# A change to a kernel

A Trainium2 kernel in raw Bass. Each change is traced through the code before it is run; then its result is given, and at the end why.

## The inputs

From the reference program:

~~~python
D_MODEL = 1024
BATCH = 1
SEQ = 1024
DEPTH = 1
CHUNK = 64
MIX_WIDTH = D_MODEL
CONV_WIDTH = MIX_WIDTH // 2
CONV_KERNEL = 31
HGRN_WIDTH = MIX_WIDTH - CONV_WIDTH
HGRN_HEAD_DIM = 128
HGRN_HEADS = HGRN_WIDTH // HGRN_HEAD_DIM
IN_WIDTH = 2 * CONV_WIDTH + 4 * HGRN_WIDTH
D_FF = -(-8 * D_MODEL // (3 * 256)) * 256
N_MOD = 6
EPS = 1e-6
kernel_name = "hymba_conformer_hgrn2_adaln_block"
_drawn_inputs = setup_inputs
def setup_inputs(seed: int = 0) -> dict:
    key = jax.random.key(seed)
    ks = jax.random.split(key, 20)
    nrm = lambda k, shape, s: jax.random.normal(k, shape, jnp.float32) * s
    gain = lambda k, shape: 1.0 + nrm(k, shape, 0.05)
    return {
        "x": nrm(ks[0], (BATCH, SEQ, D_MODEL), 1.0),
        "c": nrm(ks[1], (BATCH, D_MODEL), 1.0),
        "w_ada": nrm(ks[2], (DEPTH, D_MODEL, N_MOD * D_MODEL), D_MODEL ** -0.5),
        "b_ada": nrm(ks[3], (DEPTH, N_MOD * D_MODEL), 0.02),
        "g_pre_mix": gain(ks[4], (DEPTH, D_MODEL)),
        "g_post_mix": gain(ks[5], (DEPTH, D_MODEL)),
        "w_in": nrm(ks[6], (DEPTH, D_MODEL, IN_WIDTH), D_MODEL ** -0.5),
        "conv_w": nrm(ks[7], (DEPTH, CONV_KERNEL, CONV_WIDTH), CONV_KERNEL ** -0.5),
        "conv_b": nrm(ks[8], (DEPTH, CONV_WIDTH), 0.02),
        "conv_ln_g": gain(ks[9], (DEPTH, CONV_WIDTH)),
        "conv_ln_b": nrm(ks[10], (DEPTH, CONV_WIDTH), 0.02),
        "hgrn_lower_bounds": nrm(ks[11], (DEPTH, HGRN_WIDTH), 0.1),
        "hgrn_norm_g": gain(ks[12], (DEPTH, HGRN_HEAD_DIM)),
        "w_out": nrm(ks[13], (DEPTH, MIX_WIDTH, D_MODEL), MIX_WIDTH ** -0.5),
        "g_pre_ffn": gain(ks[14], (DEPTH, D_MODEL)),
        "g_post_ffn": gain(ks[15], (DEPTH, D_MODEL)),
        "w_ffn_in": nrm(ks[16], (DEPTH, D_MODEL, 2 * D_FF), D_MODEL ** -0.5),
        "w_ffn_out": nrm(ks[17], (DEPTH, D_FF, D_MODEL), D_FF ** -0.5),
    }
def setup_inputs(seed=0):
    import zlib
    import numpy as np
    out = dict(_drawn_inputs(seed))
    spreads = {}
    factors = {'conv_b': 6.503, 'conv_ln_g': 2.985, 'conv_ln_b': 8.0, 'hgrn_norm_g': 3.073}
    for name, (base, spread) in spreads.items():
        noise = np.random.default_rng([zlib.crc32(name.encode()), seed]).standard_normal(out[name].shape)
        drawn = base * np.exp(spread * noise) if base else spread * noise
        out[name] = __import__('jax').numpy.asarray(drawn.astype(out[name].dtype))
    for name, factor in factors.items():
        out[name] = (out[name] * factor).astype(out[name].dtype)
    return out
~~~

## The kernel

This version passes the check below. Parts that the changes do not touch are left out, as marked.

~~~python
from contextlib import ExitStack
import concourse.bass as bass
from concourse import mybir
F32 = mybir.dt.float32
F32R = mybir.dt.float32r
BF16 = mybir.dt.bfloat16
I32 = mybir.dt.int32
ALU = mybir.AluOpType
ACT = mybir.ActivationFunctionType
AX_X = mybir.AxisListType.X
ds = bass.ds
P = 128
D = 1024
S = 1024
KT = D // P
TT = S // P
HALF = 512
CHUNK = 64
TAPS = 31
HEADS = 4
CT = 4
FFT = 22
FB = FFT // 2
D_FF = FFT * P
EPS = 1e-6
HALVES = [1, 2, 4, 8, 16, 32, 64]
RAW = 2
WS = 3
N_IN = 6 * 4
N_OUT = KT
N_FFN = 3 * FFT
N_CHUNKS = N_IN + N_OUT + N_FFN
ROW_C, ROW_GPRE1, ROW_GPOST1, ROW_GPRE2, ROW_GPOST2 = 0, 8, 16, 24, 32
ROW_BADA, ROW_CB, ROW_LNG, ROW_LNB, ROW_LB, ROW_NG, ROWS = 40, 88, 92, 96, 100, 104, 105
CONV_KINDS = (("gate", 4), ("val", 0), ("i", 16), ("f", 12), ("q", 8))
CHUNKS = [(kind, t, base + t) for t in range(4) for kind, base in CONV_KINDS] + [("og", t, 20 + t) for t in range(4)]
SLOTS = ["VT", "VT", "M", "DIAG", "DIAG"] + ["S"] * 7 + ["KDT", "KDT", "C", "C", "O", "O", "OT", "OT"]
ACT_SLOTS = ("VT", "KDT", "O", "OT")
PLACES = [0, 1, 2, 4, 5, 7, 10, 13, 16, 19, 22, 25, 27, 28, 30, 31, 33, 34, 38, 39]
PLACES_LAST = [0, 0, 1, 3, 4, 6, 8, 9, 11, 13, 14, 16, 18, 19, 20, 21, 24, 25, 30, 31]
U_AT = 16
ADA_OPS = [(), (), (0, 1), (2, 3, 4), (5, 6, 7)]
TAPS_BEHIND = [0] * 17 + [1] * 9 + [2, 2, 2, 2, 2, 2, 2, 2, 3, 3, 3, 2, 2, 2]
TAPS_LEFT = [3, 3, 2, 2] + [1] * 12
TAPS_LEFT_LAST = [2] * 10 + [1, 1]
VEC_LOADS = 12
CREDIT = 1
LN_DVE = 3 * CT
class Tally:
    def __init__(self, eng, sem):
        self.eng, self.sem, self.n = eng, sem, 0
    def done(self, instruction):
        instruction.then_inc(self.sem, 1)
        self.n += 1
    def wait(self, behind=0):
        self.eng.wait_ge(self.sem, self.n - behind)
# ... lines 57 to 61 left out
def slot_count(kinds, n):
    return sum(SLOTS[m] in kinds for m in range(n))
A_HEAD = slot_count(ACT_SLOTS, len(SLOTS))
D_HEAD = len(SLOTS) - A_HEAD
def build(nc, t_in, out):
    x_d = t_in["x"].rearrange("a (i p) d -> (a p) i d", p=P)
    out_d = out.rearrange("a (i p) d -> (a p) i d", p=P)
    w_ada_d = t_in["w_ada"].rearrange("l (kt p) n -> (l p) kt n", p=P)
# ... lines 70 to 74 left out
    with ctx:
        def sem(name):
            return ctx.enter_context(nc.semaphore(name))
        def group(specs):
            made = []
            with ExitStack() as place:
                for name, shape, dt in specs:
                    made.append(place.enter_context(nc.sbuf_tensor(name, shape, dt)))
            return made
        def keep(name, shape, dt=F32):
            return ctx.enter_context(nc.sbuf_tensor(name, shape, dt))
        ident = keep("ident", [P, P])
        ones = keep("ones", [P, P])
        masks = keep("masks", [P, len(HALVES), P // 2])
        rows_a = keep("rows_a", [ROWS, P])
        rows_b = keep("rows_b", [TAPS * CT, P])
        vec = keep("vec", [P, ROWS])
        conv_w_col = keep("conv_w_col", [P, TAPS * CT])
        mod = keep("mod", [P, 48])
        cond = keep("cond", [P, KT])
        gs = keep("gs", [P, 2, KT])
        gg = keep("gg", [P, 2, KT])
        lb_tmp = keep("lb_tmp", [P, 4, HEADS])
        one_less_lb = keep("one_less_lb", [P, HEADS])
        ss = keep("ss", [P, 4, TT])
        rs = keep("rs", [P, 4, TT])
        ggb = keep("ggb", [P, D])
        raw = keep("raw", [P, RAW, D])
        w_hi = keep("w_hi", [P, WS, D], F32R)
        w_lo = keep("w_lo", [P, WS, D], F32R)
        ada0, = group([("ada0", [P, KT, 2 * D], F32)])
        ha_hi = keep("ha_hi", [P, 4, S], F32R)
        ha_lo = keep("ha_lo", [P, 4, S], F32R)
        hb_hi = keep("hb_hi", [P, 4, S], F32R)
        hb_lo = keep("hb_lo", [P, 4, S], F32R)
        x0, acc0, full0 = group([("x0", [P, TT, D], F32), ("acc0", [P, 2 * D], F32), ("full0", [P, 2, HALF], F32)])
        qk, f, tt, vt, v, pmat, kdt, state, on, ot, y4, og, ada, acc, sg, u = group([
            ("qk", [P, 2, S], F32), ("f", [P, S], F32), ("tt", [P, S], F32), ("vt", [P, S], F32),
            ("v", [P, TT, P], F32), ("pmat", [P, TT, P], F32), ("kdt", [P, TT, P], F32), ("state", [P, TT, P], F32),
# ... lines 114 to 125 left out
        pair = [ctx.enter_context(nc.psum_tensor(f"pair{i}", [P, S], F32)) for i in range(4)]
        def bank(i):
            return pair[i // 2][:, (i % 2) * HALF:(i % 2 + 1) * HALF]
        consts_ready = sem("consts_ready")
        vec_loaded = sem("vec_loaded")
        vec_turned = sem("vec_turned")
        vec_ready = sem("vec_ready")
        cond_ready = sem("cond_ready")
        x_loaded = [sem(f"x_loaded{i}") for i in range(4)]
        x1_loaded = [sem(f"x1_loaded{i}") for i in range(4)]
        ada0_loaded = [sem(f"ada0_loaded{i}") for i in range(KT)]
        ada0_used = sem("ada0_used")
        mod0_summed = sem("mod0_summed")
        mod_ready = sem("mod_ready")
        ss_ready = sem("ss_ready")
        xs_ready = sem("xs_ready")
        turned = sem("turned")
        full_ready = sem("full_ready")
        full_act = sem("full_act")
        hi_ready = sem("hi_ready")
        h_ready = sem("h_ready")
        raw_loaded = [sem(f"raw_loaded{i}") for i in range(RAW)]
        w_split = sem("w_split")
        w_used = sem("w_used")
# ... lines 150 to 197 left out
        def slot_bank(n):
            return bank(6 + n % 2)
        def chunk_freed(g):
            kind, t, _ = CHUNKS[g]
            if kind == "val":
                return u_evac, t + 1
            return chunk_evac, sum(k != "val" for k, _, _ in CHUNKS[:g + 1])
# ... lines 205 to 213 left out
        OUT_K = [4, 5, 6, 0, 1, 2, 3, 7]
        def turn_group(g):
            return g % KT, g // KT
        def out_pair(i):
            return pair[i + 2 if i < 2 else i % 2]
        def modulated(call, g):
            return full_act if g % 2 else full_ready, 8 * call + g // 2 + 1
        passed = sem("passed")
        loop_hi = sem("loop_hi")
        def apart(eng, *waits):
            for s_, n in waits:
                eng.wait_ge(s_, n)
            eng.sem_inc(passed, 1)
        block = ctx.enter_context(nc.Block())
        @block.sync
        def _(sp):
            a = lambda t, n: t.rearrange("l (r c) -> (l r) c", c=P)
            for row, name, n in ((ROW_C, "c", 8), (ROW_GPRE1, "g_pre_mix", 8), (ROW_GPOST1, "g_post_mix", 8),
                                 (ROW_GPRE2, "g_pre_ffn", 8), (ROW_GPOST2, "g_post_ffn", 8),
                                 (ROW_BADA, "b_ada", 48), (ROW_CB, "conv_b", 4), (ROW_LNG, "conv_ln_g", 4),
                                 (ROW_LNB, "conv_ln_b", 4), (ROW_LB, "hgrn_lower_bounds", 4),
                                 (ROW_NG, "hgrn_norm_g", 1)):
                sp.dma_start(rows_a[row:row + n, :], a(t_in[name], n)).then_inc(vec_loaded, 16)
            sp.dma_start(rows_b[:, :], t_in["conv_w"].rearrange("l j (t c) -> (l j t) c", c=P)).then_inc(vec_loaded, 16)
            for kt in range(2, KT):
                sp.dma_start(ada0[:, kt, :], w_ada_d[:, kt, 0:2 * D]).then_inc(ada0_loaded[kt], 16)
            for i in range(4):
                sp.dma_start(x0[:, 2 * i:2 * i + 2, :], x_d[:, 2 * i:2 * i + 2, :]).then_inc(x_loaded[i], 16)
            def load(g, src, ready):
                if ready is not None:
                    apart(sp, (w_split, ready))
                sp.dma_start(raw[:, g % RAW, :] if src.shape[1] != KT else
                             raw[:, g % RAW, :].rearrange("p (kt c) -> p kt c", kt=KT), src
                             ).then_inc(raw_loaded[g % RAW], 16)
            def load_chunk(g):
                ready = g - 1 if g >= RAW else None
                if g < N_IN:
                    base = CHUNKS[g][2]
                    load(g, w_in_d[:, :, base * P:(base + 1) * P], ready)
                else:
                    n = g - N_IN
                    load(g, w_out_d[:, OUT_K[n]:OUT_K[n] + 1, :], ready)
            def load_ada(n):
                if n >= 32:
                    return
                if n >= 2:
                    if (n - 2) % KT == 0:
                        sp.wait_ge(ada_product, n - 1)
                    else:
                        sp.wait_ge(ada_added, added(n - 2))
                t, j = divmod(n, KT)
                sp.dma_start(ada[:, n % 2, :], w_ada_d[:, j, (t + 2) * D:(t + 3) * D]).then_inc(ada_loaded[n % 2], 16)
            for g in range(RAW):
                load_chunk(g)
            load_ada(0)
            load_ada(1)
            for g in range(RAW, 4):
                load_chunk(g)
            for g in range(N_IN):
                if g + 4 < N_IN + WS:
                    load_chunk(g + 4)
# ... lines 275 to 296 left out
            for i in range(TT):
                if i < TT - 1:
                    sp.wait_ge(tail_done, TT + i + 1)
                else:
                    sp.wait_ge(last_done, 1)
                sp.dma_start(out_d[:, i, :], x1[:, i, :]).then_inc(out_stored, 16)
            sp.wait_ge(out_stored, 16 * TT)
        @block.gpsimd
        def _(pool):
            me = Tally(pool, pool_self)
            me.done(pool.memset(ident[:, :], 0.0))
            pool.memset(ones[:, :], 1.0).then_inc(consts_ready, 1)
            me.done(pool.memset(masks[:, :, :], 1.0))
            me.wait()
            pool.affine_select(out=ident[:, :], in_=ident[:, :], compare_op=ALU.not_equal, fill=1.0, base=0,
                               pattern=[[-1, P]], channel_multiplier=1).then_inc(consts_ready, 1)
            for n, half in enumerate(HALVES):
                blocks = P // (2 * half)
                m = masks[:, n, :].rearrange("s (b c) -> s b c", c=half)
                me.done(pool.affine_select(out=m, in_=m, compare_op=ALU.is_ge, fill=0.0, base=0,
                                           pattern=[[-2 * half, blocks], [0, half]], channel_multiplier=1))
                me.wait()
                me.done(pool.affine_select(out=m, in_=m, compare_op=ALU.is_ge, fill=0.0, base=half - 1,
                                           pattern=[[2 * half, blocks], [0, half]], channel_multiplier=-1))
            me.wait()
            pool.sem_inc(consts_ready, 1)
            def split(j, loads, free, to=None, after_ring=False):
                apart(pool, (raw_loaded[j % RAW], loads), *([(w_used, free)] if free is not None else []),
                      *([(ring_free, 1)] if after_ring else []))
                hi, lo = to if to is not None else (w_hi[:, j % WS, :], w_lo[:, j % WS, :])
                src = raw[:, j % RAW, :]
                me.done(pool.tensor_copy(hi, src))
                me.wait()
                pool.tensor_tensor(lo, src, hi, ALU.subtract).then_inc(w_split, 1)
            def low(g):
# ... lines 332 to 334 left out
            def split_at(g):
                split(g, 16 * (g // RAW + 1), None if g < WS else g - WS + 1)
            def add_ada(n):
                pool.wait_ge(ada_product, n + 1)
                if n % KT > 1:
                    pool.wait_ge(ada_added, added(n) - 1)
                pool.tensor_tensor(acc[:, :], acc[:, :], ada[:, n % 2, :], ALU.add).then_inc(ada_added, 1)
            def mix_head(t):
                pool.wait_ge(act_slots, A_HEAD * (t + 1))
                pool.wait_ge(*chunk_freed(20 + t))
                pool.tensor_tensor(ot[:, t, :], ot[:, t, :], og[:, :], ALU.mult).then_inc(mix_ready, 1)
            for g in range(WS):
                split_at(g)
            pool.wait_ge(h_ready, 16)
            pool.memset(pmat[:, :, :], 0.0).then_inc(p_clear, 1)
            for g in range(N_IN):
                if g > 20:
# ... lines 352 to 393 left out
        def _(act):
            me = Tally(act, act_self)
            def root_mean_square(src, junk, col, which, count):
                me.done(act.activation(junk, src, ACT.Square, accum_out=ss[:, which, col:col + 1]))
                me.wait()
                return act.activation(rs[:, which, col:col + 1], ss[:, which, col:col + 1], ACT.Sqrt,
                                      scale=1.0 / count, bias=EPS)
            for kt in range(2):
                act.dma_start(ada0[:, kt, :], w_ada_d[:, kt, 0:2 * D]).then_inc(ada0_loaded[kt], 16)
            act.wait_ge(vec_ready, 2)
            act.activation(cond[:, :], vec[:, ROW_C:ROW_C + KT], ACT.Silu).then_inc(cond_ready, 1)
            act.activation(lb_tmp[:, 1, :], lb_tmp[:, 0, :], ACT.Exp).then_inc(cond_ready, 1)
            def hi_parts(call, full, groups):
                for g in groups:
                    kt, half = turn_group(g)
                    if g % 2:
                        act.wait_ge(turned, 16 * call + g + 1)
                        if g > 1:
                            act.wait_ge(h_ready, 16 * call + g - 1)
                        act.activation(full[:, 1, :], bank(4 * call + g % 4), ACT.Identity, scale=gs[:, call, kt:kt + 1],
                                       bias=mod[:, 24 * call + kt:24 * call + kt + 1]).then_inc(full_act, 1)
                    act.wait_ge(*modulated(call, g))
                    dst = (ha_hi if kt < 4 else hb_hi)[:, kt % 4, half * HALF:(half + 1) * HALF]
                    act.activation(dst, full[:, g % 2, :], ACT.Copy).then_inc(hi_ready, 1)
            for i in range(TT):
                act.wait_ge(x_loaded[i // 2], 16)
                root_mean_square(x0[:, i, :], pair[2][:, :], i, 0, D).then_inc(ss_ready, 1)
            hi_parts(0, full0, range(16))
            act.wait_ge(vec_ready, 3)
            def high(g):
                act.wait_ge(raw_loaded[g % RAW], 16 * (g // RAW + 1))
                act.wait_ge(w_used, g - WS + 1)
                act.activation(w_hi[:, g % WS, :], raw[:, g % RAW, :], ACT.Copy).then_inc(hi_done, 1)
            def evacuate(g):
                kind, t, _ = CHUNKS[g]
                src = pair[g % 2][:, :]
                if kind == "val":
                    return
                act.wait_ge(w_used, g + 1)
                if kind == "gate":
                    if t:
                        act.wait_ge(u_evac, t)
                    act.activation(sg[:, :], src, ACT.Sigmoid).then_inc(chunk_evac, 1)
                elif kind == "i":
                    if t:
                        act.wait_ge(*slot_done(t - 1, 1))
                    act.activation(vt[:, :], src, ACT.Copy).then_inc(chunk_evac, 1)
                elif kind == "f":
                    if t:
                        act.wait_ge(*slot_done(t - 1, 13))
                        act.wait_ge(level, 8 * t)
                    me.done(act.activation(f[:, :], src, ACT.Sigmoid))
                    act.activation(qk[:, 1, :], src, ACT.Sigmoid, scale=-1.0).then_inc(chunk_evac, 1)
                    me.wait()
                    act.activation(f[:, :], f[:, :], ACT.Identity, scale=one_less_lb[:, t:t + 1],
                                   bias=lb_tmp[:, 2, t:t + 1]).then_inc(fk_ready, 1)
                    act.wait_ge(*chunk_freed(g))
                    act.activation(qk[:, 1, :], qk[:, 1, :], ACT.Copy, scale=one_less_lb[:, t:t + 1]
                                   ).then_inc(fk_ready, 1)
                elif kind == "q":
                    if t:
                        act.wait_ge(*slot_done(t - 1, 17))
                    act.activation(qk[:, 0, :], src, ACT.Silu).then_inc(chunk_evac, 1)
                else:
                    if t:
                        act.wait_ge(mix_ready, t)
                    act.activation(og[:, :], src, ACT.Silu).then_inc(chunk_evac, 1)
# ... lines 461 to 504 left out
            def ln_step(piece):
# ... lines 506 to 511 left out
                if piece == 28:
                    act.wait_ge(ln_pe, 2)
                    act.activation(ln_rs[:, :], pair[2][:, :], ACT.Ln, scale=1.0 / (CT * P), bias=EPS).then_inc(ln_act, 1)
                    act.wait_ge(ln_act, CT + 1)
                    act.activation(ln_rs[:, :], ln_rs[:, :], ACT.Exp, scale=-0.5).then_inc(ln_act, 1)
            act.wait_ge(h_ready, 16)
            for period in range(5):
                for piece in range(40 if period < 4 else 32):
                    c, k = divmod(piece, KT)
                    g = 5 * period + c
                    if k == 0:
                        if g:
                            evacuate(g - 1)
                        if WS <= g + 2 < N_IN:
                            high(g + 2)
                    if period and piece == (U_AT if period < 4 else 12):
# ... lines 528 to 593 left out
        def _(dve):
            me = Tally(dve, dve_self)
            dve.sem_inc(y_added, CREDIT)
            dve.wait_ge(vec_turned, 1)
            dve.tensor_copy(vec[:, :], pair[3][:, 0:ROWS]).then_inc(vec_ready, 1)
            me.done(dve.tensor_copy(conv_w_col[:, :], pair[3][:, P:P + TAPS * CT]))
            dve.wait_ge(vec_ready, 1)
            lbv = vec[:, ROW_LB:ROW_LB + HEADS]
            dve.tensor_tensor(lb_tmp[:, 0, :], lbv, lbv, ALU.subtract).then_inc(vec_ready, 1)
            dve.wait_ge(cond_ready, 2)
            me.done(dve.reciprocal(lb_tmp[:, 2, :], lb_tmp[:, 1, :]))
            me.wait()
            me.done(dve.tensor_tensor(lb_tmp[:, 3, :], lb_tmp[:, 1, :], lb_tmp[:, 2, :], ALU.mult))
            me.wait()
            me.done(dve.tensor_tensor(lb_tmp[:, 2, :], lb_tmp[:, 3, :], lb_tmp[:, 3, :], ALU.subtract))
            me.wait()
            dve.tensor_scalar(one_less_lb[:, :], lb_tmp[:, 2, :], -1.0, 1.0, ALU.mult, ALU.add).then_inc(vec_ready, 1)
            def normalise(dst, src, col, which):
                me.done(dve.reciprocal(rs[:, which, col:col + 1], rs[:, which, col:col + 1]))
                me.wait()
                return dve.tensor_scalar(dst, src, rs[:, which, col:col + 1], None, ALU.mult)
            for kt in range(KT):
                dve.wait_ge(ada0_loaded[kt], 16)
                if kt == 0:
                    dve.wait_ge(cond_ready, 1)
                    i_ = dve.tensor_scalar(acc0[:, :], ada0[:, 0, :], cond[:, 0:1], None, ALU.mult)
                else:
                    dve.wait_ge(ada0_used, kt)
                    i_ = dve.scalar_tensor_tensor(out=acc0[:, :], in0=ada0[:, kt, :], scalar=cond[:, kt:kt + 1],
                                                  in1=acc0[:, :], op0=ALU.mult, op1=ALU.add)
                i_.then_inc(ada0_used, 1)
            for i in range(TT):
                dve.wait_ge(ss_ready, i + 1)
                normalise(x0[:, i, :], x0[:, i, :], i, 0).then_inc(xs_ready, 1)
            dve.wait_ge(mod0_summed, 1)
            me.done(dve.tensor_tensor(mod[:, 0:16], pair[3][:, 256:272], vec[:, ROW_BADA:ROW_BADA + 16], ALU.add))
            me.wait()
            dve.scalar_tensor_tensor(out=gs[:, 0, :], in0=mod[:, 8:16], scalar=1.0,
                                     in1=vec[:, ROW_GPRE1:ROW_GPRE1 + KT], op0=ALU.add, op1=ALU.mult).then_inc(mod_ready, 1)
            dve.wait_ge(mod_ready, 1)
            def modulate(call, full, groups):
                def lo(g):
                    kt, half = turn_group(g)
                    dve.wait_ge(hi_ready, 16 * call + g + 1)
                    cols = slice(half * HALF, (half + 1) * HALF)
                    hi = (ha_hi if kt < 4 else hb_hi)[:, kt % 4, cols]
                    dve.tensor_tensor((ha_lo if kt < 4 else hb_lo)[:, kt % 4, cols], full[:, g % 2, :], hi,
                                      ALU.subtract).then_inc(h_ready, 1)
                for g in groups:
                    kt, half = turn_group(g)
                    if g % 2 == 0:
                        dve.wait_ge(turned, 16 * call + g + 1)
                        if g >= 2:
                            dve.wait_ge(h_ready, 16 * call + g - 1)
                        dve.tensor_scalar(full[:, 0, :], bank(4 * call + g % 4), gs[:, call, kt:kt + 1],
                                          mod[:, 24 * call + kt:24 * call + kt + 1], ALU.mult, ALU.add
                                          ).then_inc(full_ready, 1)
                    if g > groups[0]:
                        lo(g - 1)
                lo(groups[-1])
            modulate(0, full0, range(16))
            dve.wait_ge(h_ready, 16)
            me.done(dve.memset(u[:, 0:TAPS - 1], 0.0))
            me.wait()
            dve.wait_ge(consts_ready, 3)
            dve.wait_ge(p_clear, 1)
            def gated(t):
                dve.wait_ge(*chunk_freed(5 * t))
                dve.wait_ge(w_used, 5 * t + 2)
                if t:
                    dve.wait_ge(tap_done, 2 * TAPS * t)
                dve.tensor_tensor(u[:, TAPS - 1:], sg[:, :], pair[(5 * t + 1) % 2][:, :], ALU.mult).then_inc(u_evac, 1)
# ... lines 666 to 680 left out
            def taps(period, piece):
                behind = sum(TAPS_BEHIND)
                if period < 4 and piece > U_AT:
                    base, table, at = 2 * TAPS * period, TAPS_BEHIND, piece
                else:
                    table = TAPS_LEFT if period < 4 else TAPS_LEFT_LAST
                    if period == 0 or piece >= len(table):
                        return
                    base, at = 2 * TAPS * (period - 1) + behind, piece
                for n in range(base + sum(table[:at]), base + sum(table[:at + 1])):
                    tap(n)
# ... lines 692 to 755 left out
            def add_square(t):
                dve.wait_ge(ln_act, t + 1)
                if t > 1:
                    dve.wait_ge(ln_added, CT + t - 2)
                dve.tensor_tensor(ln_f[:, 1, :], ln_sq[:, 0, :] if t == 1 else ln_f[:, 1, :], ln_sq[:, t % 2, :], ALU.add
                                  ).then_inc(ln_added, 1)
# ... lines 762 to 772 left out
                if 22 <= piece < 25:
                    add_square(piece - 21)
            for period in range(5):
                for piece in range(40 if period < 4 else 32):
                    if period < 4 and piece == U_AT:
                        gated(period)
                    taps(period, piece)
# ... lines 780 to 882 left out
            me.done(dve.reciprocal(rs[:, 1, i:i + 1], rs[:, 1, i:i + 1]))
            me.wait()
            dve.scalar_tensor_tensor(out=x1[:, i, :], in0=tail_tmp[:, i % 2, :], scalar=rs[:, 1, i:i + 1],
                                     in1=x1[:, i, :], op0=ALU.mult, op1=ALU.add).then_inc(last_done, 1)
        @block.tensor
        def _(pe):
            pe.wait_ge(consts_ready, 2)
            pe.wait_ge(vec_loaded, 16 * VEC_LOADS)
            pe.transpose(pair[3][:, 0:ROWS], rows_a[:, :], ident[0:ROWS, 0:ROWS])
            pe.transpose(pair[3][:, P:P + TAPS * CT], rows_b[:, :], ident[0:TAPS * CT, 0:TAPS * CT]).then_inc(vec_turned, 1)
            def column_sums(src, dst, tiles):
                for n in range(tiles):
                    i_ = pe.matmul(dst[:, n:n + 1], src[:, n * P:(n + 1) * P], ones[:, 0:1], start=True, stop=True)
                return i_
            pe.wait_ge(ada0_used, KT)
            pe.wait_ge(vec_ready, 2)
            column_sums(acc0, pair[3][:, 256:272], 16).then_inc(mod0_summed, 1)
            def turn_tiles(call, src, groups):
                for g in groups:
                    kt, half = turn_group(g)
                    if g >= 4:
                        pe.wait_ge(*modulated(call, g - 4))
                    for i in range(4):
                        tile = 4 * half + i
                        pe.wait_ge(xs_ready, TT * call + tile + 1)
                        i_ = pe.transpose(bank(4 * call + g % 4)[:, i * P:(i + 1) * P],
                                          src[:, tile % src.shape[1], kt * P:(kt + 1) * P], ident[:, :])
                    i_.then_inc(turned, 1)
            turn_tiles(0, x0, range(16))
            def split_product(dst, slot, w_cols, x_hi, x_lo, first, last):
                wh, wl = w_hi[:, slot, w_cols], w_lo[:, slot, w_cols]
                steps = [(wh, x_hi), (wh, x_lo), (wl, x_hi)]
                for s_, (w, x) in enumerate(steps):
                    for half in range(2):
                        cols = slice(half * HALF, (half + 1) * HALF)
                        i_ = pe.matmul(dst[:, cols], w, x[:, cols], start=first and s_ == 0, stop=last and s_ == 2)
                return i_
# ... lines 920 to 971 left out
            def channel_sums(dst, src):
                for half in range(2):
                    cols = slice(half * HALF, (half + 1) * HALF)
                    i_ = pe.matmul(dst[:, cols], ones[:, :], src[:, cols], start=True, stop=True)
                i_.then_inc(ln_pe, 1)
            def ln_step(piece):
                if piece == 16:
                    pe.wait_ge(ln_added, CT - 1)
                    channel_sums(pair[2], ln_f[:, 0, :])
                if piece == 26:
                    pe.wait_ge(ln_added, 2 * (CT - 1))
                    pe.wait_ge(ln_dve, CT)
                    channel_sums(pair[2], ln_f[:, 1, :])
            pe.wait_ge(h_ready, 16)
            for period in range(5):
                for piece in range(40 if period < 4 else 32):
                    c, kt = divmod(piece, KT)
                    g = 5 * period + c
                    if kt == 0:
                        pe.wait_ge(w_split, g + 1)
                        if g >= 2:
                            pe.wait_ge(*chunk_freed(g - 2))
# ... lines 994 to 1024 left out
                    i_ = token_product(out_pair(i), hi[:, kt % 4, tokens], lo[:, kt % 4, tokens], wh, wl,
                                       n == 0, n == N_OUT - 1)
                return i_
            pe.wait_ge(mod_ready, 4)
            pe.wait_ge(*bank_freed(3, 19))
            gg_rows(0, pair[3])
            pe.wait_ge(*chunk_freed(N_IN - 2))
            out_tile(2, range(WS))
            pe.wait_ge(*chunk_freed(N_IN - 1))
            out_tile(3, range(WS))
            pe.wait_ge(ln_act, CT + 1)
            out_tile(0, range(WS))
            pe.wait_ge(ggb_ready, 1)
# ... lines 1038 to 1103 left out
_SHAPES = [("x", (1, S, D)), ("c", (1, D)), ("w_ada", (1, D, 6 * D)), ("b_ada", (1, 6 * D)), ("g_pre_mix", (1, D)),
# ... lines 1105 to 1108 left out
def kernel(**inputs):
# ... lines 1110 to 1113 left out
    arrays, t_in = {}, {}
    for name, shape in _SHAPES:
# ... lines 1116 to 1118 left out
        t_in[name] = nc.dram_tensor(f"in_{name}", a.shape, mybir.dt.from_np(a.dtype), kind="ExternalInput").ap()
    out = nc.dram_tensor("out", (1, S, D), F32, kind="ExternalOutput").ap()
# ... lines 1121 to 1124 left out
~~~

## The check

Each version is built for the chip and then run in the instruction-level simulator with its race detector on. The run must end, and the outputs must be finite and agree with the reference within bounds. A version can fail by a data race, a semaphore race, a deadlock, NaN or inf, wrong values, a read of memory that it has not written, or a refusal by the build. The simulator fills memory that was never written with NaN and refuses most reads of bytes that still belong to an earlier tile.

## Change 1, to the kernel above

~~~diff
--- before.py
+++ after.py
@@ -43,7 +43,7 @@
 TAPS_BEHIND = [0] * 17 + [1] * 9 + [2, 2, 2, 2, 2, 2, 2, 2, 3, 3, 3, 2, 2, 2]
 TAPS_LEFT = [3, 3, 2, 2] + [1] * 12
 TAPS_LEFT_LAST = [2] * 10 + [1, 1]
-VEC_LOADS = 12
+VEC_LOADS = 11
 CREDIT = 1
 LN_DVE = 3 * CT
 class Tally:
@@ -99,15 +99,17 @@
         ss = keep("ss", [P, 4, TT])
         rs = keep("rs", [P, 4, TT])
         ggb = keep("ggb", [P, D])
+        full0 = ggb[:, :].rearrange("p (s n) -> p s n", s=2)
+        acc0 = keep("acc0", [P, 2, 2, 2 * P])
+        scale_bias = keep("scale_bias", [P, KT])
         raw = keep("raw", [P, RAW, D])
         w_hi = keep("w_hi", [P, WS, D], F32R)
         w_lo = keep("w_lo", [P, WS, D], F32R)
-        ada0, = group([("ada0", [P, KT, 2 * D], F32)])
         ha_hi = keep("ha_hi", [P, 4, S], F32R)
         ha_lo = keep("ha_lo", [P, 4, S], F32R)
         hb_hi = keep("hb_hi", [P, 4, S], F32R)
         hb_lo = keep("hb_lo", [P, 4, S], F32R)
-        x0, acc0, full0 = group([("x0", [P, TT, D], F32), ("acc0", [P, 2 * D], F32), ("full0", [P, 2, HALF], F32)])
+        x0, ada0 = group([("x0", [P, TT, D], F32), ("ada0", [P, KT, KT, 2, P], F32)])
         qk, f, tt, vt, v, pmat, kdt, state, on, ot, y4, og, ada, acc, sg, u = group([
             ("qk", [P, 2, S], F32), ("f", [P, S], F32), ("tt", [P, S], F32), ("vt", [P, S], F32),
             ("v", [P, TT, P], F32), ("pmat", [P, TT, P], F32), ("kdt", [P, TT, P], F32), ("state", [P, TT, P], F32),
@@ -127,6 +129,8 @@
         def bank(i):
             return pair[i // 2][:, (i % 2) * HALF:(i % 2 + 1) * HALF]
         consts_ready = sem("consts_ready")
+        c_loaded = sem("c_loaded")
+        c_turned = sem("c_turned")
         vec_loaded = sem("vec_loaded")
         vec_turned = sem("vec_turned")
         vec_ready = sem("vec_ready")
@@ -134,7 +138,9 @@
         x_loaded = [sem(f"x_loaded{i}") for i in range(4)]
         x1_loaded = [sem(f"x1_loaded{i}") for i in range(4)]
         ada0_loaded = [sem(f"ada0_loaded{i}") for i in range(KT)]
-        ada0_used = sem("ada0_used")
+        acc_ready = sem("acc_ready")
+        full0_ready = sem("full0_ready")
+        mod0_ready = sem("mod0_ready")
         mod0_summed = sem("mod0_summed")
         mod_ready = sem("mod_ready")
         ss_ready = sem("ss_ready")
@@ -217,7 +223,9 @@
         def out_pair(i):
             return pair[i + 2 if i < 2 else i % 2]
         def modulated(call, g):
-            return full_act if g % 2 else full_ready, 8 * call + g // 2 + 1
+            return full_act if g % 2 else full_ready, 8 * (call - 1) + g // 2 + 1
+        def group_bank(g):
+            return bank(4 + g % 4)
         passed = sem("passed")
         loop_hi = sem("loop_hi")
         def apart(eng, *waits):
@@ -227,18 +235,6 @@
         block = ctx.enter_context(nc.Block())
         @block.sync
         def _(sp):
-            a = lambda t, n: t.rearrange("l (r c) -> (l r) c", c=P)
-            for row, name, n in ((ROW_C, "c", 8), (ROW_GPRE1, "g_pre_mix", 8), (ROW_GPOST1, "g_post_mix", 8),
-                                 (ROW_GPRE2, "g_pre_ffn", 8), (ROW_GPOST2, "g_post_ffn", 8),
-                                 (ROW_BADA, "b_ada", 48), (ROW_CB, "conv_b", 4), (ROW_LNG, "conv_ln_g", 4),
-                                 (ROW_LNB, "conv_ln_b", 4), (ROW_LB, "hgrn_lower_bounds", 4),
-                                 (ROW_NG, "hgrn_norm_g", 1)):
-                sp.dma_start(rows_a[row:row + n, :], a(t_in[name], n)).then_inc(vec_loaded, 16)
-            sp.dma_start(rows_b[:, :], t_in["conv_w"].rearrange("l j (t c) -> (l j t) c", c=P)).then_inc(vec_loaded, 16)
-            for kt in range(2, KT):
-                sp.dma_start(ada0[:, kt, :], w_ada_d[:, kt, 0:2 * D]).then_inc(ada0_loaded[kt], 16)
-            for i in range(4):
-                sp.dma_start(x0[:, 2 * i:2 * i + 2, :], x_d[:, 2 * i:2 * i + 2, :]).then_inc(x_loaded[i], 16)
             def load(g, src, ready):
                 if ready is not None:
                     apart(sp, (w_split, ready))
@@ -265,10 +261,17 @@
                 sp.dma_start(ada[:, n % 2, :], w_ada_d[:, j, (t + 2) * D:(t + 3) * D]).then_inc(ada_loaded[n % 2], 16)
             for g in range(RAW):
                 load_chunk(g)
+            for i in range(4):
+                sp.dma_start(x0[:, 2 * i:2 * i + 2, :], x_d[:, 2 * i:2 * i + 2, :]).then_inc(x_loaded[i], 16)
+            columns = w_ada_d[:, :, 0:2 * D].rearrange("p j (s n) -> p j s n", s=2)
+            for kt in range(KT):
+                for s_ in range(2):
+                    sp.dma_start(ada0[:, kt, :, s_, :], columns[:, :, s_, kt * P:(kt + 1) * P]).then_inc(ada0_loaded[kt], 16)
+            for g in range(RAW, 4):
+                load_chunk(g)
+            sp.wait_ge(h_ready, 16)
             load_ada(0)
             load_ada(1)
-            for g in range(RAW, 4):
-                load_chunk(g)
             for g in range(N_IN):
                 if g + 4 < N_IN + WS:
                     load_chunk(g + 4)
@@ -306,20 +309,9 @@
             me = Tally(pool, pool_self)
             me.done(pool.memset(ident[:, :], 0.0))
             pool.memset(ones[:, :], 1.0).then_inc(consts_ready, 1)
-            me.done(pool.memset(masks[:, :, :], 1.0))
             me.wait()
             pool.affine_select(out=ident[:, :], in_=ident[:, :], compare_op=ALU.not_equal, fill=1.0, base=0,
                                pattern=[[-1, P]], channel_multiplier=1).then_inc(consts_ready, 1)
-            for n, half in enumerate(HALVES):
-                blocks = P // (2 * half)
-                m = masks[:, n, :].rearrange("s (b c) -> s b c", c=half)
-                me.done(pool.affine_select(out=m, in_=m, compare_op=ALU.is_ge, fill=0.0, base=0,
-                                           pattern=[[-2 * half, blocks], [0, half]], channel_multiplier=1))
-                me.wait()
-                me.done(pool.affine_select(out=m, in_=m, compare_op=ALU.is_ge, fill=0.0, base=half - 1,
-                                           pattern=[[2 * half, blocks], [0, half]], channel_multiplier=-1))
-            me.wait()
-            pool.sem_inc(consts_ready, 1)
             def split(j, loads, free, to=None, after_ring=False):
                 apart(pool, (raw_loaded[j % RAW], loads), *([(w_used, free)] if free is not None else []),
                       *([(ring_free, 1)] if after_ring else []))
@@ -343,8 +335,21 @@
                 pool.wait_ge(act_slots, A_HEAD * (t + 1))
                 pool.wait_ge(*chunk_freed(20 + t))
                 pool.tensor_tensor(ot[:, t, :], ot[:, t, :], og[:, :], ALU.mult).then_inc(mix_ready, 1)
-            for g in range(WS):
+            for g in range(2):
                 split_at(g)
+            me.done(pool.memset(masks[:, :, :], 1.0))
+            me.wait()
+            for n, half in enumerate(HALVES):
+                blocks = P // (2 * half)
+                m = masks[:, n, :].rearrange("s (b c) -> s b c", c=half)
+                me.done(pool.affine_select(out=m, in_=m, compare_op=ALU.is_ge, fill=0.0, base=0,
+                                           pattern=[[-2 * half, blocks], [0, half]], channel_multiplier=1))
+                me.wait()
+                me.done(pool.affine_select(out=m, in_=m, compare_op=ALU.is_ge, fill=0.0, base=half - 1,
+                                           pattern=[[2 * half, blocks], [0, half]], channel_multiplier=-1))
+            me.wait()
+            pool.sem_inc(consts_ready, 1)
+            split_at(2)
             pool.wait_ge(h_ready, 16)
             pool.memset(pmat[:, :, :], 0.0).then_inc(p_clear, 1)
             for g in range(N_IN):
@@ -398,11 +403,17 @@
                 me.wait()
                 return act.activation(rs[:, which, col:col + 1], ss[:, which, col:col + 1], ACT.Sqrt,
                                       scale=1.0 / count, bias=EPS)
-            for kt in range(2):
-                act.dma_start(ada0[:, kt, :], w_ada_d[:, kt, 0:2 * D]).then_inc(ada0_loaded[kt], 16)
-            act.wait_ge(vec_ready, 2)
-            act.activation(cond[:, :], vec[:, ROW_C:ROW_C + KT], ACT.Silu).then_inc(cond_ready, 1)
-            act.activation(lb_tmp[:, 1, :], lb_tmp[:, 0, :], ACT.Exp).then_inc(cond_ready, 1)
+            a = lambda t, n: t.rearrange("l (r c) -> (l r) c", c=P)
+            act.dma_start(rows_a[ROW_C:ROW_C + KT, :], a(t_in["c"], KT)).then_inc(c_loaded, 16)
+            for row, name, n in ((ROW_BADA, "b_ada", 48), (ROW_GPRE1, "g_pre_mix", 8), (ROW_GPOST1, "g_post_mix", 8),
+                                 (ROW_GPRE2, "g_pre_ffn", 8), (ROW_GPOST2, "g_post_ffn", 8),
+                                 (ROW_CB, "conv_b", 4), (ROW_LNG, "conv_ln_g", 4),
+                                 (ROW_LNB, "conv_ln_b", 4), (ROW_LB, "hgrn_lower_bounds", 4),
+                                 (ROW_NG, "hgrn_norm_g", 1)):
+                act.dma_start(rows_a[row:row + n, :], a(t_in[name], n)).then_inc(vec_loaded, 16)
+            act.dma_start(rows_b[:, :], t_in["conv_w"].rearrange("l j (t c) -> (l j t) c", c=P)).then_inc(vec_loaded, 16)
+            act.wait_ge(c_turned, 1)
+            act.activation(cond[:, :], pair[3][:, 256:256 + KT], ACT.Silu).then_inc(cond_ready, 1)
             def hi_parts(call, full, groups):
                 for g in groups:
                     kt, half = turn_group(g)
@@ -418,7 +429,20 @@
             for i in range(TT):
                 act.wait_ge(x_loaded[i // 2], 16)
                 root_mean_square(x0[:, i, :], pair[2][:, :], i, 0, D).then_inc(ss_ready, 1)
-            hi_parts(0, full0, range(16))
+            for kt in range(KT):
+                for half in range(2):
+                    g = 2 * kt + half
+                    act.wait_ge(turned, g + 1)
+                    if g >= 2:
+                        act.wait_ge(h_ready, g - 1)
+                    act.activation(full0[:, half, :], group_bank(g), ACT.Identity, scale=gs[:, 0, kt:kt + 1],
+                                   bias=mod[:, kt:kt + 1]).then_inc(full0_ready, 1)
+                for half in range(2):
+                    act.wait_ge(full0_ready, 2 * kt + half + 1)
+                    dst = (ha_hi if kt < 4 else hb_hi)[:, kt % 4, half * HALF:(half + 1) * HALF]
+                    act.activation(dst, full0[:, half, :], ACT.Copy).then_inc(hi_ready, 1)
+            act.wait_ge(vec_ready, 2)
+            act.activation(lb_tmp[:, 1, :], lb_tmp[:, 0, :], ACT.Exp).then_inc(cond_ready, 1)
             act.wait_ge(vec_ready, 3)
             def high(g):
                 act.wait_ge(raw_loaded[g % RAW], 16 * (g // RAW + 1))
@@ -515,13 +539,14 @@
                     act.wait_ge(ln_act, CT + 1)
                     act.activation(ln_rs[:, :], ln_rs[:, :], ACT.Exp, scale=-0.5).then_inc(ln_act, 1)
             act.wait_ge(h_ready, 16)
+            evacuate(0)
+            high(WS)
             for period in range(5):
-                for piece in range(40 if period < 4 else 32):
+                for piece in range(0 if period else 16, 40 if period < 4 else 32):
                     c, k = divmod(piece, KT)
                     g = 5 * period + c
                     if k == 0:
-                        if g:
-                            evacuate(g - 1)
+                        evacuate(g - 1)
                         if WS <= g + 2 < N_IN:
                             high(g + 2)
                     if period and piece == (U_AT if period < 4 else 12):
@@ -595,42 +620,75 @@
             me = Tally(dve, dve_self)
             dve.sem_inc(y_added, CREDIT)
             dve.wait_ge(vec_turned, 1)
-            dve.tensor_copy(vec[:, :], pair[3][:, 0:ROWS]).then_inc(vec_ready, 1)
-            me.done(dve.tensor_copy(conv_w_col[:, :], pair[3][:, P:P + TAPS * CT]))
+            dve.tensor_copy(vec[:, :], bank(7)[:, 0:ROWS]).then_inc(vec_ready, 1)
+            me.done(dve.tensor_copy(conv_w_col[:, :], bank(7)[:, P:P + TAPS * CT]))
             dve.wait_ge(vec_ready, 1)
             lbv = vec[:, ROW_LB:ROW_LB + HEADS]
             dve.tensor_tensor(lb_tmp[:, 0, :], lbv, lbv, ALU.subtract).then_inc(vec_ready, 1)
-            dve.wait_ge(cond_ready, 2)
-            me.done(dve.reciprocal(lb_tmp[:, 2, :], lb_tmp[:, 1, :]))
-            me.wait()
-            me.done(dve.tensor_tensor(lb_tmp[:, 3, :], lb_tmp[:, 1, :], lb_tmp[:, 2, :], ALU.mult))
-            me.wait()
-            me.done(dve.tensor_tensor(lb_tmp[:, 2, :], lb_tmp[:, 3, :], lb_tmp[:, 3, :], ALU.subtract))
-            me.wait()
-            dve.tensor_scalar(one_less_lb[:, :], lb_tmp[:, 2, :], -1.0, 1.0, ALU.mult, ALU.add).then_inc(vec_ready, 1)
+            me.done(dve.tensor_scalar(scale_bias[:, :], vec[:, ROW_BADA + KT:ROW_BADA + 2 * KT], 1.0, None, ALU.add))
+            def lower_bounds():
+                dve.wait_ge(cond_ready, 2)
+                me.done(dve.reciprocal(lb_tmp[:, 2, :], lb_tmp[:, 1, :]))
+                me.wait()
+                me.done(dve.tensor_tensor(lb_tmp[:, 3, :], lb_tmp[:, 1, :], lb_tmp[:, 2, :], ALU.mult))
+                me.wait()
+                me.done(dve.tensor_tensor(lb_tmp[:, 2, :], lb_tmp[:, 3, :], lb_tmp[:, 3, :], ALU.subtract))
+                me.wait()
+                dve.tensor_scalar(one_less_lb[:, :], lb_tmp[:, 2, :], -1.0, 1.0, ALU.mult, ALU.add).then_inc(vec_ready, 1)
             def normalise(dst, src, col, which):
                 me.done(dve.reciprocal(rs[:, which, col:col + 1], rs[:, which, col:col + 1]))
                 me.wait()
                 return dve.tensor_scalar(dst, src, rs[:, which, col:col + 1], None, ALU.mult)
-            for kt in range(KT):
-                dve.wait_ge(ada0_loaded[kt], 16)
-                if kt == 0:
-                    dve.wait_ge(cond_ready, 1)
-                    i_ = dve.tensor_scalar(acc0[:, :], ada0[:, 0, :], cond[:, 0:1], None, ALU.mult)
-                else:
-                    dve.wait_ge(ada0_used, kt)
-                    i_ = dve.scalar_tensor_tensor(out=acc0[:, :], in0=ada0[:, kt, :], scalar=cond[:, kt:kt + 1],
-                                                  in1=acc0[:, :], op0=ALU.mult, op1=ALU.add)
-                i_.then_inc(ada0_used, 1)
+            def sum_rows(kt, rows):
+                for j in rows:
+                    src = ada0[:, kt, j, :, :].rearrange("p s n -> p (s n)")
+                    dst = acc0[:, kt % 2, j % 2, :]
+                    if j == 0:
+                        dve.wait_ge(ada0_loaded[kt], 32)
+                    if j < 2:
+                        i_ = dve.tensor_scalar(dst, src, cond[:, j:j + 1], None, ALU.mult)
+                    else:
+                        me.wait(behind=1)
+                        i_ = dve.scalar_tensor_tensor(out=dst, in0=src, scalar=cond[:, j:j + 1], in1=dst,
+                                                      op0=ALU.mult, op1=ALU.add)
+                    me.done(i_)
+                if rows[-1] == KT - 1:
+                    me.wait()
+                    dve.sem_inc(acc_ready, 1)
+            def scale_shift(kt):
+                dve.wait_ge(mod0_summed, kt + 1)
+                sums = group_bank(2 * kt)
+                dve.scalar_tensor_tensor(out=gs[:, 0, kt:kt + 1], in0=sums[:, 1:2], scalar=scale_bias[:, kt:kt + 1],
+                                         in1=vec[:, ROW_GPRE1 + kt:ROW_GPRE1 + kt + 1], op0=ALU.add, op1=ALU.mult)
+                dve.tensor_tensor(mod[:, kt:kt + 1], sums[:, 0:1], vec[:, ROW_BADA + kt:ROW_BADA + kt + 1], ALU.add
+                                  ).then_inc(mod0_ready, 1)
+            def low_half(g):
+                kt, half = divmod(g, 2)
+                dve.wait_ge(hi_ready, g + 1)
+                cols = slice(half * HALF, (half + 1) * HALF)
+                hi, lo = (ha_hi, ha_lo) if kt < 4 else (hb_hi, hb_lo)
+                dve.tensor_tensor(lo[:, kt % 4, cols], full0[:, half, :], hi[:, kt % 4, cols], ALU.subtract
+                                  ).then_inc(h_ready, 1)
             for i in range(TT):
                 dve.wait_ge(ss_ready, i + 1)
                 normalise(x0[:, i, :], x0[:, i, :], i, 0).then_inc(xs_ready, 1)
-            dve.wait_ge(mod0_summed, 1)
-            me.done(dve.tensor_tensor(mod[:, 0:16], pair[3][:, 256:272], vec[:, ROW_BADA:ROW_BADA + 16], ALU.add))
-            me.wait()
-            dve.scalar_tensor_tensor(out=gs[:, 0, :], in0=mod[:, 8:16], scalar=1.0,
-                                     in1=vec[:, ROW_GPRE1:ROW_GPRE1 + KT], op0=ALU.add, op1=ALU.mult).then_inc(mod_ready, 1)
-            dve.wait_ge(mod_ready, 1)
+            dve.wait_ge(cond_ready, 1)
+            sum_rows(0, range(KT))
+            for kt in range(KT):
+                if kt < KT - 1:
+                    sum_rows(kt + 1, range(2))
+                scale_shift(kt)
+                if kt:
+                    low_half(2 * kt - 2)
+                if kt < KT - 1:
+                    sum_rows(kt + 1, range(2, 5))
+                if kt:
+                    low_half(2 * kt - 1)
+                if kt < KT - 1:
+                    sum_rows(kt + 1, range(5, KT))
+            low_half(2 * KT - 2)
+            low_half(2 * KT - 1)
+            lower_bounds()
             def modulate(call, full, groups):
                 def lo(g):
                     kt, half = turn_group(g)
@@ -651,7 +709,6 @@
                     if g > groups[0]:
                         lo(g - 1)
                 lo(groups[-1])
-            modulate(0, full0, range(16))
             dve.wait_ge(h_ready, 16)
             me.done(dve.memset(u[:, 0:TAPS - 1], 0.0))
             me.wait()
@@ -773,7 +830,7 @@
                 if 22 <= piece < 25:
                     add_square(piece - 21)
             for period in range(5):
-                for piece in range(40 if period < 4 else 32):
+                for piece in range(0 if period else 16, 40 if period < 4 else 32):
                     if period < 4 and piece == U_AT:
                         gated(period)
                     taps(period, piece)
@@ -887,16 +944,15 @@
         @block.tensor
         def _(pe):
             pe.wait_ge(consts_ready, 2)
+            pe.wait_ge(c_loaded, 16)
+            pe.transpose(pair[3][:, 256:256 + KT], rows_a[0:KT, :], ident[0:KT, 0:KT]).then_inc(c_turned, 1)
             pe.wait_ge(vec_loaded, 16 * VEC_LOADS)
-            pe.transpose(pair[3][:, 0:ROWS], rows_a[:, :], ident[0:ROWS, 0:ROWS])
-            pe.transpose(pair[3][:, P:P + TAPS * CT], rows_b[:, :], ident[0:TAPS * CT, 0:TAPS * CT]).then_inc(vec_turned, 1)
+            pe.transpose(bank(7)[:, 0:ROWS], rows_a[:, :], ident[0:ROWS, 0:ROWS])
+            pe.transpose(bank(7)[:, P:P + TAPS * CT], rows_b[:, :], ident[0:TAPS * CT, 0:TAPS * CT]).then_inc(vec_turned, 1)
             def column_sums(src, dst, tiles):
                 for n in range(tiles):
                     i_ = pe.matmul(dst[:, n:n + 1], src[:, n * P:(n + 1) * P], ones[:, 0:1], start=True, stop=True)
                 return i_
-            pe.wait_ge(ada0_used, KT)
-            pe.wait_ge(vec_ready, 2)
-            column_sums(acc0, pair[3][:, 256:272], 16).then_inc(mod0_summed, 1)
             def turn_tiles(call, src, groups):
                 for g in groups:
                     kt, half = turn_group(g)
@@ -908,7 +964,31 @@
                         i_ = pe.transpose(bank(4 * call + g % 4)[:, i * P:(i + 1) * P],
                                           src[:, tile % src.shape[1], kt * P:(kt + 1) * P], ident[:, :])
                     i_.then_inc(turned, 1)
-            turn_tiles(0, x0, range(16))
+            def mod_sums(kt):
+                pe.wait_ge(acc_ready, kt + 1)
+                if kt >= 2:
+                    pe.wait_ge(full0_ready, 2 * kt - 3)
+                for s_ in range(2):
+                    for part in range(2):
+                        i_ = pe.matmul(group_bank(2 * kt)[:, s_:s_ + 1], acc0[:, kt % 2, part, s_ * P:(s_ + 1) * P],
+                                       ones[:, 0:1], start=part == 0, stop=part == 1)
+                i_.then_inc(mod0_summed, 1)
+            def turn_x(kt):
+                pe.wait_ge(mod0_ready, kt + 1)
+                for half in range(2):
+                    g = 2 * kt + half
+                    if g >= 4:
+                        pe.wait_ge(full0_ready, g - 3)
+                    for i in range(4):
+                        pe.wait_ge(xs_ready, 4 * half + i + 1)
+                        i_ = pe.transpose(group_bank(g)[:, i * P:(i + 1) * P],
+                                          x0[:, 4 * half + i, kt * P:(kt + 1) * P], ident[:, :])
+                    i_.then_inc(turned, 1)
+            pe.wait_ge(cond_ready, 1)
+            pe.wait_ge(vec_ready, 2)
+            for kt in range(2):
+                mod_sums(kt)
+                turn_x(kt)
             def split_product(dst, slot, w_cols, x_hi, x_lo, first, last):
                 wh, wl = w_hi[:, slot, w_cols], w_lo[:, slot, w_cols]
                 steps = [(wh, x_hi), (wh, x_lo), (wl, x_hi)]
@@ -982,9 +1062,22 @@
                     pe.wait_ge(ln_added, 2 * (CT - 1))
                     pe.wait_ge(ln_dve, CT)
                     channel_sums(pair[2], ln_f[:, 1, :])
-            pe.wait_ge(h_ready, 16)
+            pe.wait_ge(w_split, 2)
+            for kt in range(KT):
+                pe.wait_ge(h_ready, 2 * kt + 2)
+                hi, lo = (ha_hi, ha_lo) if kt < 4 else (hb_hi, hb_lo)
+                for g in range(2):
+                    i_ = split_product(pair[g], g, slice(kt * P, (kt + 1) * P), hi[:, kt % 4, :], lo[:, kt % 4, :],
+                                       kt == 0, kt == KT - 1)
+                    if kt == KT - 1:
+                        i_.then_inc(w_used, 1)
+                    elif kt < KT - 2:
+                        if g == 0:
+                            mod_sums(kt + 2)
+                        else:
+                            turn_x(kt + 2)
             for period in range(5):
-                for piece in range(40 if period < 4 else 32):
+                for piece in range(0 if period else 16, 40 if period < 4 else 32):
                     c, kt = divmod(piece, KT)
                     g = 5 * period + c
                     if kt == 0:
@@ -1025,7 +1118,7 @@
                     i_ = token_product(out_pair(i), hi[:, kt % 4, tokens], lo[:, kt % 4, tokens], wh, wl,
                                        n == 0, n == N_OUT - 1)
                 return i_
-            pe.wait_ge(mod_ready, 4)
+            pe.wait_ge(mod_ready, 3)
             pe.wait_ge(*bank_freed(3, 19))
             gg_rows(0, pair[3])
             pe.wait_ge(*chunk_freed(N_IN - 2))
~~~

### Trace

1. The diff, hunk by hunk.
- `VEC_LOADS` 12 to 11.
- Buffers: `full0` becomes a view of `ggb`. `acc0` (4 KiB) and `scale_bias` (32 B) are kept. `ada0` moves beside `x0`, shape [P,8,8,2,128].
- Semaphores: `c_loaded`, `c_turned`, `acc_ready`, `full0_ready`, `mod0_ready` in; `ada0_used` out. `modulated` counts from call 1; `group_bank(g)` is banks 4..7.
- SP: vector loads removed, ada0 in column blocks, `load_ada(0/1)` behind `h_ready` 16.
- Pool: masks after splits 0 and 1.
- ACT: vector loads, `cond` from PSUM, new full/hi loop, Exp later, `evacuate(0)`, `high(WS)` before the periods.
- DVE: per-tile sums, `scale_shift`, `low_half`, late `lower_bounds`; period 0 from piece 16.
- PE: c transpose, vectors to bank 7, `mod_sums`, `turn_x`, chunks 0 and 1 inside the head; `mod_ready` wait 4 to 3.

2. Vector loads. The ACT list has b_ada, four gains, conv_b, two ln rows, lb and ng: 10, plus `rows_b`: 11. `c` counts on `c_loaded`, which PE waits for before both transposes. All 105 rows are therefore written.

3. Space. Keeps: 64 KiB for ha/hb, 24 for w, 8 raw, 4 ggb, 4 acc0, about 5.5 of small ones: about 109.5 KiB. The first group is x0 32 + ada0 64 = 96 KiB, total about 205.5 against about 208 usable. The second group's shapes are partly left out. Its visible members plus natural sizes give a similar figure, but the exact total cannot be formed.

4. Overlays. `x0` and `ada0` now share bytes with `qk`...`u`, and `ada0` no longer with ha/hb. Who writes the second group early? SP `load_ada` follows `sp.wait_ge(h_ready, 16)`; pool's `pmat` memset, DVE's `u` memset and ACT's `evacuate(0)` all follow `h_ready` 16. The sixteenth increment is `low_half(15)`, behind hi, full, `turned` 16 (x0 reads) and `acc_ready` 8 (ada0 reads). Closed on every printed writer.

5. ada0 contents. `columns` splits 2D into s=0 (shift), s=1 (scale). Each DMA fills [P,8,128] of one kt; two give 32, matching `wait_ge(ada0_loaded[kt], 32)`. Row j*128+p meets `cond[:, j]`. The matmul over `acc0[..., s_*P:...]` with ones sums partitions, and parts 0 and 1 add even and odd j. `gs` = (sum + (b+1))·g, using BADA+8+kt; the shift uses BADA+kt. Same algebra as before.

6. `me.wait(behind=1)`. At j=2, n counts j=0 and j=1, so j=0 is complete, the writer of that part. At j=5, after `scale_shift` and `low_half` (which do not touch `me`), j=3 is complete. At j=7 j=5 is complete. After j=7 a full wait precedes `acc_ready`. `scale_bias` is covered by the full waits in `normalise`.

7. acc0 reuse. `sum_rows(kt+1, range(2))` overwrites the slot of kt-1. Does PE still read it? `scale_shift(kt-1)` already waited `mod0_summed` kt, so no.

8. `gs` has no increment of its own; `mod0_ready` sits on the next DVE instruction. Can PE overwrite the sums, or ACT read `gs`, before it ends? The Trainium skill describes VectorE as strict FIFO whose next operation starts only when the pipe has emptied. Cross-engine readers thus sit behind the later completion; DVE itself never reads `gs` here. Closed on that ordering.

9. PSUM banks. ACT's squares use banks 4, 5; `mod_sums(0)` needs `acc_ready` 1, after all eight `ss_ready`. The c transpose is in bank 6, read by Silu; vectors go to bank 7, read by DVE: different banks. `mod_sums(1)` in bank 6 follows `cond_ready` 1. `turn_x(1)` half 1 in bank 7 follows `mod0_ready` 2, after the copies. kt=2: `mod_sums` to bank 4 waits `full0_ready` 1 (g=0 evacuated). g=5 waits 2. kt=7: g=14 waits 11, g=10's evacuation, same bank 6. Sums are read before transposes through `mod0_ready`. The second column's start clears bits only after the first column's pair is finished. Weights products use banks 0..3, apart.

10. full0. ACT writes half for g after `h_ready` g-1, which is `low_half(g-2)`, same half. g=2 waits 1, g=15 waits 14. Its own reads wait on `full0_ready` 2kt+half+1. `ggb`'s real writer is later, after the gg rows; its lines are left out.

11. Deadlock. First trips: DVE `sum_rows(0)` gives acc 1; PE sums 0; DVE `scale_shift(0)`, finishes `sum_rows(1)`; PE `turn_x(0)`, sums 1, then `turn_x(1)` after `scale_shift(1)`. PE then waits `w_split` 2 (pool splits 0 and 1 need only raw loads) and `h_ready` 2, from DVE loop 1. `mod_sums(2)` needs acc 3, which ends DVE loop 1. `scale_shift(2)` frees `turn_x(2)`, and DVE then waits hi 3 and 4 from ACT kt=1, whose `turned` 3, 4 are already past. Last: `mod_sums(7)` sits in PE kt=5 after `h_ready` 12, `low_half(11)`, DVE loop 6, before `scale_shift(7)`. No cycle. kt=6 and 7 run only products.

12. Tail of the head. ACT Exp waits `vec_ready` 2, gives `cond_ready` 2; `lower_bounds` gives `vec_ready` 3. SP loads 2 and 3 wait splits 1 and 2, which precede the masks; load 4 waits split 3, after them. `consts_ready` is still 1, 2 then 3 in order.

13. Period 0 from piece 16. `w_used` gets its 2 increments at kt=7. PE g=2 waits `w_split` 3 and `chunk_freed(0)` = `chunk_evac` 1, from `evacuate(0)`. `high(3)` waits raw_loaded[1] 32 and `w_used` 1, as before. `evacuate(1)` and `high(4)` come at piece 16. DVE `gated(0)` is at 16, and `ADA_OPS` for c=0, 1 are empty. The DVE, ACT and PE bodies beyond this are partly left out.

14. Call 1 counts. `turned`, `hi_ready`, `h_ready` still reach 16 and `xs_ready` 8. `full_ready`/`full_act` start at 0, matching `8 * (call - 1)`. `mod_ready` lost one increment and its printed wait dropped by one; further waits or increments of it are left out.

15. Weighing. No printed line fails. The riskiest access is the transpose over the sums in `group_bank(2 * kt)`, closed by `pe.wait_ge(mod0_ready, kt + 1)` with VectorE's order. What remains is the uncomputable space total and unseen `mod_ready` uses. The forecast is a pass.

Verdict before the run: it passes the check (chance of passing: 82 in 100).

### Result

The version passed the check. It also gave the right result on a Trainium2 chip.

## Why change 1 passed

A near version failed with a data race:

~~~text
PsumBankConflict: PSUM bank conflict (core 0): PE WRITE(pair3) and the earlier Activation READ(pair3) both use PSUM bank 6, partitions 0-31, and nothing orders them: the earlier instruction is Activation instruction #13 and engine PE is only synchronized with Activation instructions through #0.
Prior Instruction I-704 : ACT Activation wait:S[c_turned]>=1 out=[dt.float32@cond_set:[[8, 128], [1, 8]]] in=[dt.float32@pair3_set+256:[[1024, 128], [1, 8]], 0, 1, 0] func=ActivationFunctionType.Silu  update:S[cond_ready]++1
[cut]
~~~

From that version to this one:

~~~diff
--- before.py
+++ after.py
@@ -621,6 +621,6 @@
             dve.sem_inc(y_added, CREDIT)
             dve.wait_ge(vec_turned, 1)
-            dve.tensor_copy(vec[:, :], pair[3][:, 0:ROWS]).then_inc(vec_ready, 1)
-            me.done(dve.tensor_copy(conv_w_col[:, :], pair[3][:, P:P + TAPS * CT]))
+            dve.tensor_copy(vec[:, :], bank(7)[:, 0:ROWS]).then_inc(vec_ready, 1)
+            me.done(dve.tensor_copy(conv_w_col[:, :], bank(7)[:, P:P + TAPS * CT]))
             dve.wait_ge(vec_ready, 1)
             lbv = vec[:, ROW_LB:ROW_LB + HEADS]
@@ -948,6 +948,6 @@
             pe.transpose(pair[3][:, 256:256 + KT], rows_a[0:KT, :], ident[0:KT, 0:KT]).then_inc(c_turned, 1)
             pe.wait_ge(vec_loaded, 16 * VEC_LOADS)
-            pe.transpose(pair[3][:, 0:ROWS], rows_a[:, :], ident[0:ROWS, 0:ROWS])
-            pe.transpose(pair[3][:, P:P + TAPS * CT], rows_b[:, :], ident[0:TAPS * CT, 0:TAPS * CT]).then_inc(vec_turned, 1)
+            pe.transpose(bank(7)[:, 0:ROWS], rows_a[:, :], ident[0:ROWS, 0:ROWS])
+            pe.transpose(bank(7)[:, P:P + TAPS * CT], rows_b[:, :], ident[0:TAPS * CT, 0:TAPS * CT]).then_inc(vec_turned, 1)
             def column_sums(src, dst, tiles):
                 for n in range(tiles):
@@ -1119,5 +1119,5 @@
                                        n == 0, n == N_OUT - 1)
                 return i_
-            pe.wait_ge(mod_ready, 4)
+            pe.wait_ge(mod_ready, 3)
             pe.wait_ge(*bank_freed(3, 19))
             gg_rows(0, pair[3])
~~~

The place most easily broken is the start of the head, where three engines use `pair[3]`. PE turns `c` into `pair[3][:, 256:256 + KT]`, which is bank 6, and ACT's Silu reads it after `c_turned`. PE then waits only for `vec_loaded` and transposes the vector rows. Nothing there waits for the Silu.

In the near version those transposes wrote `pair[3][:, 0:ROWS]` and `pair[3][:, P:P + TAPS * CT]`, columns 0 to 251. These are disjoint from the Silu's columns 256 to 263 but in the same bank 6. The message names this pair: PE WRITE(pair3) against the ACT READ by I-704, with PE synchronized with ACT only through #0. The rule comes from the message and the Trainium skill's page on PSUM: engines must be kept apart by bank and quadrant, not by address.

Here `bank(7)[:, 0:ROWS]` and `bank(7)[:, P:P + TAPS * CT]`, with DVE's copies from the same bank, put the unordered pair in different banks. The next PE write into bank 6, `mod_sums(1)`, follows `pe.wait_ge(cond_ready, 1)`. In the kernel before the change `cond` was read from `vec` in SBUF, so the pair did not exist.

The last hunk drops `mod_ready` to 3 because call 0's increment is gone; its effect alone is not run.

The trace in hindsight. The forecast was right. Step 9 decided it: "vectors go to bank 7, read by DVE: different banks", with `cond_ready` 1 before `mod_sums(1)`. It never said that PE's vector transposes have no wait on the Silu, and step 15 named another access as riskiest.

Step 8 is false in "whose next operation starts only when the pipe has emptied": the Trainium skill's VectorE page adds that a next operation that is not held starts earlier, and that the DRAIN is not a data-visibility fence. The run accepted the `gs` order, which leaves the page's warning standing.

Steps 3, 4, 10, 13 and 14 rested partly on left-out lines. The build and run settle the space total and the `mod_ready` counts.

To carry over. When a change lets an engine read a PSUM result early, list every later access by another engine to that same bank and quadrant, reads included, whatever its columns, and find the wait that orders it behind that reader, directly or through a later instruction; if nothing orders it, add a wait or move the access to another bank or quadrant.
